# A change to a kernel

A Trainium2 kernel in raw Bass. Each change is traced through the code before it is run; then its result is given, and at the end why.

## The inputs

From the reference program:

~~~python
D_MODEL = 1024
BATCH = 1
SEQ = 256
DEPTH = 2
CHUNK = 64
HEAD_DIM = 64
SWA_HEADS = 8
SWA_KV_HEADS = 2
SWA_WINDOW = 128
WINDOW_CHUNKS = SWA_WINDOW // CHUNK
NUM_BUCKETS = 32
MAX_DISTANCE = 128
GLA_HEADS = 4
GLA_DK = 64
GLA_DV = 128
GLA_GATE_RANK = 16
GLA_GATE_TAU = 16.0
CONV_CH = 512
CONV_K = 3
BRANCH_WIDTH = 512
N_BRANCH = 3
MEM_LEN = 256
X_HEADS = 4
X_HEAD_DIM = D_MODEL // X_HEADS
DENSE_FF = 2816
N_EXPERTS = 8
TOP_K = 2
EXPERT_FF = 3584
MOE_BLOCK = 128
N_DENSE = (DEPTH + 1) // 2
N_MOE = DEPTH // 2
LN_EPS = 1e-5
DEEPNORM_ALPHA = (2 * DEPTH) ** 0.25
DEEPNORM_BETA = (8 * DEPTH) ** -0.25
IN_SPLITS = [SWA_HEADS * HEAD_DIM, SWA_KV_HEADS * HEAD_DIM, SWA_KV_HEADS * HEAD_DIM,
             GLA_HEADS * GLA_DK, GLA_HEADS * GLA_DK, GLA_HEADS * GLA_DV, GLA_HEADS * GLA_DV, GLA_GATE_RANK,
             CONV_CH, CONV_CH, CONV_CH,
             N_BRANCH * D_MODEL]
D_IN = sum(IN_SPLITS)
kernel_name = 'hybrid_gated_swa_gla_conv_moe_deepnorm'
~~~

The reference program's inputs, by name, type and shape:

~~~text
x: float32 [1, 256, 1024]
mem: float32 [1, 256, 1024]
w_in: float32 [2, 1024, 6928]
b_merge: float32 [2, 3, 1024]
attn_sink: float32 [2, 8]
rel_bias: float32 [32, 8]
w_alpha2: float32 [2, 16, 256]
b_alpha2: float32 [2, 256]
gla_gain: float32 [2, 512]
conv_w: float32 [2, 3, 512]
w_branch: float32 [2, 3, 512, 1024]
w_out: float32 [2, 1024, 1024]
ln1_g: float32 [2, 1024]
ln1_b: float32 [2, 1024]
w_xq: float32 [2, 1024, 1024]
w_xkv: float32 [2, 1024, 2048]
w_xo: float32 [2, 1024, 1024]
ln2_g: float32 [2, 1024]
ln2_b: float32 [2, 1024]
w_ff_gu: float32 [1, 1024, 5632]
w_ff_d: float32 [1, 2816, 1024]
w_router: float32 [1, 1024, 8]
b_router: float32 [1, 8]
w_e_gu: float32 [1, 8, 1024, 7168]
w_e_d: float32 [1, 8, 3584, 1024]
ln3_g: float32 [2, 1024]
ln3_b: float32 [2, 1024]
~~~

## The kernel

This version passes the check below. Parts that the changes do not touch are left out, as marked.

~~~python
from contextlib import ExitStack
import concourse.bass as bass
from concourse import mybir
F32 = mybir.dt.float32
F32R = mybir.dt.float32r
I32 = mybir.dt.int32
U32 = mybir.dt.uint32
ALU = mybir.AluOpType
ACT = mybir.ActivationFunctionType
AX = mybir.AxisListType
P = 128
DEPTH = 2
T = 256
TT = T // P
D = 1024
KD = D // P
CHUNK = 64
NC = T // CHUNK
BUCKETS = 32
SWA_HEADS = 8
PAIRS = 4
RANK = 16
BRANCH = 512
KB = BRANCH // P
FF = 2816
EXPERTS = 8
# ... lines 27 to 30 left out
REL = 192
UNIT = 2048
RAW = 6
SPLIT = 3
C_Q, C_K, C_V, C_BQ, C_BK, C_BV, C_BR, C_LR, C_CB, C_CC, C_CH, C_G = (
# ... lines 36 to 42 left out
class Plan:
    def __init__(self):
# ... lines 45 to 47 left out
        self.bank = {}
        self.before = {}
# ... lines 50 to 55 stand in the diff
            if banks is None:
# ... lines 57 to 62 left out
        self.bank[key] = got
    def unit(self, key, floats=UNIT, n=1, ring=0, banks=None):
        self.unit_no[key] = len(self.units)
        self.units.append((key, floats))
# ... lines 67 to 73 stand in the diff
        self.take(key, n, ring, banks)
# ... lines 75 to 83 stand in the diff
        p.unit((l, "bk"))
# ... lines 85 to 111 left out
        for half in range(2):
            for b in range(3):
                p.unit((l, "gate", half, b, 0))
# ... lines 115 to 128 stand in the diff
        p.unit((l, "xq", 2))
# ... lines 130 to 140 left out
        p.step((l, "xo", 3))
# ... lines 142 to 148 stand in the diff
                p.unit((l, "fu", n))
            for n in range(FF // 256):
                last = n == FF // 256 - 1
                p.unit((l, "fd", n), n=0)
                if n == 0:
                    p.take((l, "ffn"), 4, 4)
# ... lines 155 to 161 stand in the diff
    if not first:
# ... lines 163 to 187 left out
def hybrid_layers(nc, t, scratch, out):
    dense = plan_dense()
# ... lines 190 to 195 left out
    U0 = len(dense.units)
    S0 = route.steps
    ctx = ExitStack()
    with ctx:
        KIB = 1024
        base = (nc.sbuf_base + 63) // 64 * 64
        def at(name, shape, dt, off):
            return nc.alloc_sbuf_tensor_at(name, shape, dt, offset=base + int(off))
        def sem(name):
            return ctx.enter_context(nc.semaphore(name))
# ... lines 206 to 209 left out
        xT_hi = at("xT_hi", [P, KD, T], F32R, 104 * KIB)
        xT_lo = at("xT_lo", [P, KD, T], F32R, 112 * KIB)
# ... lines 212 to 217 stand in the diff
        cu = at("cu", [P, KB, T + 8], F32, A0 + 28 * KIB)
        cy = at("cy", [P, KB, T], F32, A0 + 33 * KIB)
        merged_hi = at("merged_hi", [P, KD, T], F32R, A0 + 24 * KIB)
        merged_lo = at("merged_lo", [P, KD, T], F32R, A0 + 32 * KIB)
# ... lines 222 to 224 left out
        gates = at("gates", [P, 2, 4, T], F32, A0 + 40 * KIB)
# ... lines 226 to 233 left out
        gla = at("gla", [P, TT, BRANCH], F32, A0 + 52.5 * KIB)
# ... lines 235 to 241 stand in the diff
        xprob = at("xprob", [P, 4, TT, T], F32, A0 + 48 * KIB)
# ... lines 243 to 248 stand in the diff
        hT_lo = at("hT_lo", [P, NF, T], F32R, A0 + 22 * KIB)
# ... lines 250 to 260 left out
        acc = at("acc", [P, TT, D], F32, 104 * KIB)
# ... lines 262 to 265 left out
        def small(name, shape, dt=F32):
            n = 1
            for s in shape[1:]:
                n *= s
            o = off[0]
            off[0] += (4 * n + 31) // 32 * 32
            return at(name, shape, dt, o)
        mats = small("mats", [P, 3, P])
        ident, later, earlier = (mats[:, i, :] for i in range(3))
        ones = small("ones", [P, P])
        ind = small("ind", [P, 4])
        bias = small("bias", [P, PAIRS, P])
# ... lines 278 to 284 stand in the diff
        w_rt_lo = small("w_rt_lo", [P, KD, EXPERTS], F32R)
# ... lines 286 to 290 left out
# ... lines 291 to 297 stand in the diff
# ... lines 298 to 319 left out
        onehot = at("onehot", [BUCKETS, REL], F32, A0)
        table = at("table", [BUCKETS, SWA_HEADS], F32, A0 + 1 * KIB)
        diag = at("diag", [SWA_HEADS, REL], F32, A0 + 2 * KIB)
        iota = at("iota", [P, P], F32, 118 * KIB)
        iota8 = at("iota8", [P, EXPERTS], F32, 118.5 * KIB)
        bank = [ctx.enter_context(nc.psum_tensor(f"bank{i}", [P, 512], F32)) for i in range(8)]
# ... lines 326 to 329 left out
        step_done = sem("step_done")
        drained = [sem(f"drained{i}") for i in range(8)]
# ... lines 332 to 338 stand in the diff
        gain_loaded = sem("gain_loaded")
        zeroed = sem("zeroed")
        ln_loaded = sem("ln_loaded")
# ... lines 342 to 354 left out
        yb_ready = sem("yb_ready")
        state_ready = sem("state_ready")
        y_ready = sem("y_ready")
        gate_used = sem("gate_used")
        sum_ready = sem("sum_ready")
        var_ready = sem("var_ready")
# ... lines 361 to 366 stand in the diff
# ... lines 367 to 377 left out
        router_ready = sem("router_ready")
        picked_ready = sem("picked_ready")
# ... lines 380 to 385 stand in the diff
                return unit_done, dense.unit_no[key] + 1
            return step_done, dense.step_no[key] + 1
# ... lines 388 to 432 left out
        for i, (key, _) in enumerate(dense.units):
# ... lines 434 to 437 left out
        def _(sp):
# ... lines 439 to 477 left out
            sp.wait_ge(routed, 1)
            over = sp.value_load(ovi[0:1, 0:1], min_val=0, max_val=OVER)
            with sp.If(over > 0):
                with sp.Fori(0, OVER) as m:
# ... lines 482 to 488 stand in the diff
        def _(pool):
            links = [0]
            def link(ins):
                links[0] += 1
                ins.then_inc(pool_link, 1)
# ... lines 494 to 503 stand in the diff
# ... lines 504 to 513 left out
            pool.dma_start(scratch.rearrange("(h i r) -> h i r", h=SWA_HEADS, i=CHUNK),
                           diag[:, :].unsqueeze(1).to_broadcast((SWA_HEADS, CHUNK, REL))).then_inc(bias_out, 16)
            pool.wait_ge(bias_out, 16)
            for g in range(2):
                src = bass.AP(scratch.tensor, scratch.offset + 4 * g * CHUNK * REL + CHUNK - 1,
                              [[REL - 1, CHUNK], [CHUNK * REL, PAIRS], [1, P]])
                load(bias[64 * g:64 * g + 64, :, :], src, bias_loaded)
# ... lines 521 to 560 stand in the diff
                links[0] += 1
                ins.then_inc(act_link, 1)
                act.wait_ge(act_link, links[0])
            def round_until(n):
                for u in range(split[0], min(n, U0)):
                    act.wait_ge(raw_loaded[u % RAW], raw_target[u])
                    if u >= SPLIT:
                        act.wait_ge(unit_done, u - SPLIT + 1)
                    f = dense.units[u][1]
                    act.activation(w_hi[:, u % SPLIT, 0:f], raw[:, u % RAW, 0:f], ACT.Copy).then_inc(hi_ready, 1)
                split[0] = max(split[0], n)
            def ready(key):
                round_until(dense.before[key] + SPLIT)
                act.wait_ge(*product(key))
            def done(ins, key, i=0):
# ... lines 576 to 591 stand in the diff
                    ready((l, "q", n))
                    src = pb((l, "q", n))[:, :].rearrange("p (t c i) -> p t c i", t=2, c=NC)
                    act.activation(q_bd[0:64, 2 * n:2 * n + 2, :, 0:64], src[0:64], ACT.Copy, scale=CHUNK ** -0.5)
                    done(act.activation(q_bd[64:P, 2 * n:2 * n + 2, :, 64:P], src[64:P], ACT.Copy,
                                        scale=CHUNK ** -0.5), (l, "q", n))
                ready((l, "bv", 0))
                done(act.activation(bv[:, :, 0:256], pb((l, "bv", 0))[:, :], ACT.Copy), (l, "bv", 0))
                ready((l, "z"))
                link(act.activation(kdec[:, 0, :, :], pb((l, "z"))[:, :], ACT.Abs))
                link(act.activation(kdec[:, 0, :, :], kdec[:, 0, :, :], ACT.Exp, scale=-1.0))
                act.activation(log_a[:, :, :], kdec[:, 0, :, :], ACT.Ln, bias=1.0).then_inc(log1p_ready, 1)
# ... lines 603 to 629 left out
                for half in range(2):
                    for b in range(3):
                        n = (l * 2 + half) * 3 + b
                        if n % 6 >= 2 or l:
                            act.wait_ge(gate_used, n - 1)
                        for i in range(2):
                            key = (l, "gate", half, b, i)
                            ready(key)
                            for j in range(2):
                                tile = b * KD + 4 * half + 2 * i + j
# ... lines 640 to 651 stand in the diff
# ... lines 652 to 675 left out
# ... lines 676 to 683 stand in the diff
                        if n >= 2:
# ... lines 685 to 692 stand in the diff
            def x_hi(r, use0):
                for i in range(2):
                    act.wait_ge(step_done, r)
                    act.activation(xe_hi[:, 4 * i:4 * i + 4, :], bank[i][:, :], ACT.Copy).then_inc(drained[i], 1)
# ... lines 697 to 734 left out
            for i in range(2):
                act.activation(xe_hi[:, 4 * i:4 * i + 4, :], bank[i][:, :], ACT.Copy).then_inc(drained[i], 1)
# ... lines 737 to 740 left out
# ... lines 741 to 747 stand in the diff
            links = [0]
            def link(ins):
                links[0] += 1
                ins.then_inc(dve_link, 1)
                dve.wait_ge(dve_link, links[0])
            def rest_until(n):
                for u in range(split[0], min(n, U0)):
                    dve.wait_ge(hi_ready, u + 1)
                    f = dense.units[u][1]
# ... lines 757 to 764 stand in the diff
            def pb(key, i=0):
                return bank[dense.bank[key][i][0]]
# ... lines 767 to 812 stand in the diff
# ... lines 813 to 950 left out
                done(dve.tensor_tensor(cy[:, 2:4, :], pb(key)[:, :].rearrange("p (c t) -> p c t", c=2), cy[:, 2:4, :],
                                       ALU.mult), key)
# ... lines 953 to 959 stand in the diff
                        key = (l, "branch", half, br_no)
# ... lines 961 to 965 left out
                        if br_no == 0:
# ... lines 967 to 970 left out
                            for i in range(2):
                                b, m = dense.bank[key][i]
# ... lines 973 to 1003 stand in the diff
                    dve.tensor_reduce(xmx[:, h, :], pb(key)[:, :].rearrange("p (t m) -> p t m", t=TT), AX.X, ALU.max,
                                      negate=True).then_inc(xmax_ready, 1)
                def xattn_prob(h):
                    dve.wait_ge(xexp_ready, 4 * l + h + 1)
                    link(dve.reciprocal(xrec[:, h, :], xsum[:, h, :]))
                    dve.sem_inc(drained[dense.bank[(l, "xs", h)][0][0]], 1)
# ... lines 1010 to 1024 left out
                xattn_max(3)
# ... lines 1026 to 1038 stand in the diff
                    b, m = dense.bank[(l, "fg", n)][0]
# ... lines 1040 to 1045 left out
                    src = fprod[:, n % 2, :].rearrange("p (k t) -> p k t", k=2)
# ... lines 1047 to 1062 stand in the diff
            dve.tensor_tensor(lg[:, :, :], bank[4][:, 0:TT * EXPERTS].rearrange("p (t e) -> p t e", t=TT),
                              b_rt[:, :].unsqueeze(1).to_broadcast((P, TT, EXPERTS)), ALU.add).then_inc(drained[4], 1)
# ... lines 1065 to 1175 left out
            with dve.If(over > 0):
                with dve.Fori(0, OVER) as m:
# ... lines 1178 to 1185 stand in the diff
                pe.matmul(dst, l_hi, r_hi, start=first, stop=False)
# ... lines 1187 to 1192 left out
            def begin(key):
# ... lines 1194 to 1196 left out
                hi, lo = weights(key)
# ... lines 1198 to 1219 stand in the diff
            def begin_step(key):
                await_banks(pe, dense.bank[key])
            def after(key, i=0):
                b, n = dense.bank[key][i]
                pe.wait_ge(drained[b], n + 1)
            def transposes(key, src, k0):
                begin_step(key)
                for k in range(2):
                    for i in range(TT):
# ... lines 1229 to 1249 stand in the diff
                    toks = slice(CHUNK * w, CHUNK * w + P)
                    for k in range(KD):
# ... lines 1252 to 1257 stand in the diff
                token_form((l, "bk"), xT_hi, xT_lo)
# ... lines 1259 to 1267 left out
                for c in range(NC):
# ... lines 1269 to 1273 left out
                    last.then_inc(step_done, 1)
# ... lines 1275 to 1280 stand in the diff
                    last = pe.matmul(dst, lrT[0:RANK + 1, P * i:P * i + P], alpha2[0:RANK + 1, l, :], start=True, stop=True)
                last.then_inc(step_done, 1)
# ... lines 1283 to 1345 left out
                for half in range(2):
                    for b in range(3):
# ... lines 1348 to 1351 left out
                        if half == 0 and b == 1:
# ... lines 1353 to 1374 stand in the diff
# ... lines 1375 to 1418 left out
                for h in range(4):
# ... lines 1420 to 1434 stand in the diff
                for n in range(FF // 256):
                    pe.wait_ge(h_ready, n + 1)
                    hi, lo = (w.rearrange("p (k n) -> p k n", k=2) for w in begin((l, "fd", n)))
                    for k in range(2):
                        kk = 2 * n + k
                        for i in range(TT):
                            toks = slice(P * i, P * i + P)
                            for h in range(2):
                                cols = slice(512 * h, 512 * h + 512)
# ... lines 1444 to 1452 stand in the diff
# ... lines 1453 to 1563 left out
    mats = np.stack([np.eye(P), (same & (n[:, None] > n[None, :])) / 16.0, n[:, None] < n[None, :]])
    ind = np.zeros((P, 4))
# ... lines 1566 to 1569 left out
    half, exact = BUCKETS // 2, BUCKETS // 4
# ... lines 1571 to 1573 left out
    onehot = np.zeros((BUCKETS, REL))
    onehot[bucket, np.arange(len(rel))] = 1.0
# ... lines 1576 to 1580 left out
def kernel(**inputs):
# ... lines 1582 to 1585 left out
# ... lines 1586 to 1591 stand in the diff
# ... lines 1592 to 1596 left out
~~~

## The check

Each version is built for the chip and then run in the instruction-level simulator with its race detector on. The run must end, and the outputs must be finite and agree with the reference within bounds. A version can fail by a data race, a semaphore race, a deadlock, NaN or inf, wrong values, a read of memory that it has not written, or a refusal by the build. The simulator fills memory that was never written with NaN and refuses most reads of bytes that still belong to an earlier tile.

## Change 1, to the kernel above

~~~diff
--- before.py
+++ after.py
@@ -50,6 +50,7 @@
         self.used = [0] * 8
         self.steps = 0
         self.ring = {0: 0, 4: 0}
+        self.rounded = {}
     def take(self, key, n, ring, banks=None):
         got = []
         for i in range(n):
@@ -67,7 +68,9 @@
         self.before[key] = len(self.units)
         if n:
             self.take(key, n, ring, banks)
-    def step(self, key, n=1, ring=4, banks=None):
+    def step(self, key, n=1, ring=4, banks=None, rounded=False):
+        if rounded:
+            self.rounded[key] = len(self.rounded) + 1
         self.step_no[key] = self.steps
         self.steps += 1
         self.before[key] = len(self.units)
@@ -75,9 +78,11 @@
 def plan_dense():
     p = Plan()
     for i in range(4):
-        p.step(("xT", 0, 0, i))
+        p.step(("xT", 0, 0, i), rounded=True)
     for l in range(DEPTH):
         p.unit((l, "kv"), n=2)
+        if l == 0:
+            p.step("bias")
         p.unit((l, "q", 0))
         p.unit((l, "q", 1))
         p.unit((l, "lr"), floats=KD * RANK)
@@ -115,14 +120,15 @@
                 p.unit((l, "gate", half, b, 1))
                 p.unit((l, "branch", half, b), n=2)
         for n in range(4):
+            p.step((l, "memT", n), rounded=True)
+        for n in range(4):
             p.unit((l, "out", n))
-            p.step((l, "memT", n))
         for n in range(4):
             p.unit((l, "xk", n))
+        for i in range(4):
+            p.step(("xT", l, 1, i), rounded=True)
         for n in range(4):
             p.unit((l, "xv", n))
-        for i in range(4):
-            p.step(("xT", l, 1, i))
         p.unit((l, "xq", 0))
         p.unit((l, "xq", 1))
         p.step((l, "xs", 0))
@@ -142,7 +148,7 @@
         for n in range(4):
             p.unit((l, "xw", n))
         for i in range(4):
-            p.step(("xT", l, 2, i))
+            p.step(("xT", l, 2, i), rounded=True)
         if l == 0:
             for n in range(FF // 256):
                 p.unit((l, "fg", n))
@@ -155,7 +161,7 @@
             p.unit_no[(l, "ffn")] = p.unit_no[(l, "fd", FF // 256 - 1)]
             p.before[(l, "ffn")] = len(p.units)
             for i in range(4):
-                p.step(("xT", 1, 0, i))
+                p.step(("xT", 1, 0, i), rounded=True)
     return p
 def plan_expert(first):
     p = Plan()
@@ -212,6 +218,7 @@
         A0 = 120 * KIB
         y_hi = at("y_hi", [P, 3, KB, T], F32R, A0)
         y_lo = at("y_lo", [P, 3, KB, T], F32R, A0 + 12 * KIB)
+        gain = at("gain", [P, BRANCH], F32, A0 + 20 * KIB)
         q_bd = at("q_bd", [P, PAIRS, NC, P], F32, A0 + 24 * KIB)
         prob = at("prob", [P, NC, PAIRS, P], F32, A0 + 32 * KIB)
         cc = at("cc", [P, KB, T], F32, A0 + 24 * KIB)
@@ -235,7 +242,7 @@
         msum = at("msum", [P, 4, T], F32, A0 + 64.5 * KIB)
         memT_hi = at("memT_hi", [P, KD, T], F32R, A0)
         memT_lo = at("memT_lo", [P, KD, T], F32R, A0 + 8 * KIB)
-        mem_tok = at("mem_tok", [P, TT, D], F32, A0 + 16 * KIB)
+        mem_tok = at("mem_tok", [P, TT, D], F32, A0 + 48 * KIB)
         xkT = at("xkT", [P, KD, T], F32, A0 + 24 * KIB)
         xv = at("xv", [P, TT, D], F32, A0 + 32 * KIB)
         xqT = at("xqT", [P, KD, T], F32, A0 + 40 * KIB)
@@ -243,6 +250,7 @@
         xprobT = at("xprobT", [P, 4, TT, T], F32, A0 + 64 * KIB)
         xoT_hi = at("xoT_hi", [P, KD, T], F32R, A0)
         xoT_lo = at("xoT_lo", [P, KD, T], F32R, A0 + 8 * KIB)
+        xn = at("xn", [P, 2, T], F32, A0 + 54 * KIB)
         ln_gb = at("ln_gb", [P, 2, D], F32, A0 + 56 * KIB)
         NF = FF // P
         hT_hi = at("hT_hi", [P, NF, T], F32R, A0)
@@ -278,7 +286,6 @@
         sink = small("sink", [P, DEPTH, PAIRS])
         w_conv = small("w_conv", [P, DEPTH, 3, KB])
         b_gate = small("b_gate", [P, DEPTH, 3 * KD])
-        gain = small("gain", [P, BRANCH])
         alpha2 = small("alpha2", [P, DEPTH, T])
         w_rt = small("w_rt", [P, KD, EXPERTS])
         w_rt_hi = small("w_rt_hi", [P, KD, EXPERTS], F32R)
@@ -291,7 +298,8 @@
         sk = small("sk", [P, NC, PAIRS])
         dec = small("dec", [P, 2, NC])
         ms = small("ms", [P, TT, 4])
-        stats = small("stats", [P, TT, 2, 6])
+        ln_f = small("ln_f", [P, 2, 3 * DEPTH, KD])
+        stats = small("stats", [P, TT, 4, 6])
         mv = small("mv", [P, TT, 2])
         rstd = small("rstd", [P, TT])
         nmr = small("nmr", [P, TT])
@@ -332,7 +340,7 @@
         x_loaded = sem("x_loaded")
         const_loaded = sem("const_loaded")
         bias_in = sem("bias_in")
-        bias_mm = sem("bias_mm")
+        mats_loaded = sem("mats_loaded")
         bias_diag = sem("bias_diag")
         bias_out = sem("bias_out")
         bias_loaded = sem("bias_loaded")
@@ -361,6 +369,9 @@
         sqrt_ready = sem("sqrt_ready")
         scale_ready = sem("scale_ready")
         act_normed = sem("act_normed")
+        dve_normed = sem("dve_normed")
+        rounded = sem("rounded")
+        merged_ready = sem("merged_ready")
         ln_dve = sem("ln_dve")
         ln_pool = sem("ln_pool")
         xmax_ready = sem("xmax_ready")
@@ -380,6 +391,7 @@
         routed = sem("routed")
         xtok_ready = sem("xtok_ready")
         out_sent = sem("out_sent")
+        CONSTS = 16 * 12
         block = ctx.enter_context(nc.Block())
         def product(key):
             if key in dense.unit_no:
@@ -482,7 +494,7 @@
                     e = sp.value_load(ovi[0:1, bass.ds(m + 1, 1)], min_val=0, max_val=EXPERTS - 1)
                     expert(m + EXPERTS, e)
             for i in range(TT):
-                sp.wait_ge(ln_dve if i == 0 else ln_pool, 3 * DEPTH)
+                sp.wait_ge(*((ln_dve, 1) if i == 0 else (ln_pool, 3 * DEPTH)))
                 sp.dma_start(out[0, i * P:(i + 1) * P, :], x[:, i, :]).then_inc(out_sent, 16)
             sp.wait_ge(out_sent, 16 * TT)
         @block.gpsimd
@@ -494,10 +506,10 @@
                 pool.wait_ge(pool_link, links[0])
             def load(dst, src, s=const_loaded):
                 pool.dma_start(dst, src).then_inc(s, 16)
-            load(mats[:, :, :], t["c_mats"].rearrange("i p n -> p i n"))
-            load(ind[:, :], t["c_ind"])
             load(table[:, :], t["rel_bias"], bias_in)
             load(onehot[:, :], t["c_onehot"], bias_in)
+            load(ind[:, :], t["c_ind"])
+            load(ln_f[:, :, :, :].rearrange("p a n k -> p (a n k)"), t["ln_f"].rearrange("p a n k -> p (a n k)"))
             load(alpha2[0:RANK, :, :], t["w_alpha2"].rearrange("l r n -> r l n"))
             load(alpha2[RANK:RANK + 1, :, :], t["b_alpha2"].rearrange("(o l) n -> o l n", o=1))
             load(w_conv[:, :, :, :].rearrange("p l k c -> p (l k c)"),
@@ -521,40 +533,47 @@
             def zero_offdiagonal(l):
                 if l:
                     pool.wait_ge(*product(("xT", 1, 0, 0)))
-                else:
-                    pool.wait_ge(bias_mm, 1)
                 link(pool.memset(q_bd[0:64, :, :, 64:P].rearrange("p a b n -> p (a b) n"), 0.0))
                 link(pool.memset(q_bd[64:P, :, :, 0:64].rearrange("p a b n -> p (a b) n"), 0.0))
                 link(pool.memset(state[0:64, :, :, P:T].rearrange("p a b n -> p (a b) n"), 0.0))
                 pool.memset(state[64:P, :, :, 0:P].rearrange("p a b n -> p (a b) n"), 0.0).then_inc(zeroed, 1)
                 pool.wait_ge(zeroed, l + 2)
-            def layer_norm(n, g, b, l, free):
-                pool.wait_ge(*free)
-                pool.dma_start(ln_gb[:, 0, :], g[l:l + 1, :].to_broadcast((P, D))).then_inc(ln_loaded, 16)
-                pool.dma_start(ln_gb[:, 1, :], b[l:l + 1, :].to_broadcast((P, D))).then_inc(ln_loaded, 16)
+            def load_gains(n):
+                l, w = divmod(n, 3)
+                for i, v in enumerate((f"ln{w + 1}_g", f"ln{w + 1}_b")):
+                    pool.dma_start(ln_gb[:, i, :], t[v][l:l + 1, :].to_broadcast((P, D))).then_inc(ln_loaded, 16)
+            def gain_and_bias(i):
+                link(pool.tensor_tensor(x[:, i, :], x[:, i, :], ln_gb[:, 0, :], ALU.mult))
+                return pool.tensor_tensor(x[:, i, :], x[:, i, :], ln_gb[:, 1, :], ALU.add)
+            def layer_norm(n, transposed):
+                load_gains(n)
                 pool.wait_ge(ln_loaded, 32 * (n + 1))
-                pool.wait_ge(act_normed, n + 1)
-                link(pool.tensor_tensor(x[:, 1, :], x[:, 1, :], ln_gb[:, 0, :], ALU.mult))
-                pool.tensor_tensor(x[:, 1, :], x[:, 1, :], ln_gb[:, 1, :], ALU.add).then_inc(ln_pool, 1)
+                pool.wait_ge(*product(transposed + (3,)))
+                link(gain_and_bias(0))
+                gain_and_bias(1).then_inc(ln_pool, 1)
                 pool.wait_ge(ln_pool, n + 1)
             for l in range(DEPTH):
+                zero_offdiagonal(l)
+                load(gain[:, :], t["gla_gain"][l:l + 1, :].to_broadcast((P, BRANCH)), gain_loaded)
                 if l:
-                    pool.wait_ge(yb_ready, 1)
-                load(gain[:, :], t["gla_gain"][l:l + 1, :].to_broadcast((P, BRANCH)), gain_loaded)
-                zero_offdiagonal(l)
-                pool.wait_ge(*product((l, "branch", 1, 2)))
+                    layer_norm(2, ("xT", 1, 0))
+                pool.wait_ge(*product((l, "ybT", 1)))
                 pool.dma_start(mem_tok[:, :, :], t["mem"].rearrange("o (t p) d -> p (o t) d", p=P))\
                     .then_inc(mem_loaded, 16)
-                layer_norm(3 * l, t["ln1_g"], t["ln1_b"], l, product((l, "branch", 1, 2)))
-                layer_norm(3 * l + 1, t["ln2_g"], t["ln2_b"], l, (ln_dve, 3 * l + 1))
-                if l == 0:
-                    layer_norm(2, t["ln3_g"], t["ln3_b"], l, (ln_dve, 2))
+                pool.wait_ge(*product((l, "branch", 1, 2)))
+                layer_norm(3 * l, ("xT", l, 1))
+                layer_norm(3 * l + 1, ("xT", l, 2))
             pool.wait_ge(step_done, route.step_no["logits"] + 1)
             load(iota[:, :], t["c_iota"][0:1, :].to_broadcast((P, P)), late_loaded)
             load(iota8[:, :], t["c_iota"][0:1, 0:EXPERTS].to_broadcast((P, EXPERTS)), late_loaded)
-            layer_norm(5, t["ln3_g"], t["ln3_b"], 1, (ln_dve, 5))
+            load_gains(3 * DEPTH - 1)
+            pool.wait_ge(ln_loaded, 32 * 3 * DEPTH)
+            pool.wait_ge(act_normed, 6 * DEPTH)
+            gain_and_bias(1).then_inc(ln_pool, 1)
+            pool.wait_ge(ln_pool, 3 * DEPTH)
         @block.scalar
         def _(act):
+            act.dma_start(mats[:, :, :], t["c_mats"].rearrange("i p n -> p i n")).then_inc(mats_loaded, 16)
             split = [0]
             links = [0]
             def link(ins):
@@ -576,16 +595,31 @@
                 ins.then_inc(drained[dense.bank[key][i][0]], 1)
             def pb(key, i=0):
                 return bank[dense.bank[key][i][0]]
-            def normalize(n):
+            def normalize(n, src=x):
                 act.wait_ge(var_ready, n + 1)
                 act.activation(rstd[:, :], nmr[:, :], ACT.Sqrt).then_inc(sqrt_ready, 1)
                 act.wait_ge(scale_ready, n + 1)
-                act.activation(x[:, 1, :], x[:, 1, :], ACT.Identity, scale=rstd[:, 1:2], bias=nmr[:, 1:2])\
-                   .then_inc(act_normed, 1)
+                for h in range(2):
+                    cols = slice(512 * h, 512 * h + 512)
+                    act.activation(x[:, 1, cols], src[:, 1, cols], ACT.Identity, scale=rstd[:, 1:2], bias=nmr[:, 1:2])\
+                       .then_inc(act_normed, 1)
+            def round_product(key, dst, n=None, ahead=SPLIT):
+                round_until(dense.before[key] + ahead)
+                act.wait_ge(*product(key))
+                src = pb(key)[:, :].rearrange("p (k t) -> p k t", k=2)
+                i = key[-1]
+                if n is None:
+                    act.activation(dst[:, 2 * i:2 * i + 2, :], src, ACT.Copy).then_inc(rounded, 1)
+                    return
+                for k in range(2 * i, 2 * i + 2):
+                    ins = act.activation(dst[:, k, :], src[:, k - 2 * i, :], ACT.Identity, scale=ln_f[:, 0, n, k:k + 1],
+                                         bias=ln_f[:, 1, n, k:k + 1])
+                ins.then_inc(rounded, 1)
+            for i in range(4):
+                round_product(("xT", 0, 0, i), xT_hi, ahead=2)
+            act.wait_ge(const_loaded, CONSTS)
             for l in range(DEPTH):
                 ready((l, "kv"))
-                if l == 0:
-                    act.wait_ge(bias_mm, 1)
                 done(act.activation(vwin[:, :, :], pb((l, "kv"), 1)[:, 0:3 * P], ACT.Copy), (l, "kv"), 1)
                 act.wait_ge(zeroed, l + 2)
                 for n in range(2):
@@ -640,12 +674,15 @@
                                 ins = act.activation(gates[:, n % 2, 2 * i + j, :], pb(key)[:, T * j:T * j + T],
                                                      ACT.Sigmoid, bias=b_gate[:, l, tile:tile + 1])
                             done(ins, key)
-                round_until(dense.before[(l, "memT", 3)] + SPLIT)
+                for n in range(4):
+                    round_product((l, "memT", n), memT_hi)
+                round_until(dense.before[(l, "out", 3)] + SPLIT)
+                normalize(3 * l)
                 for n in range(4):
                     ready((l, "xk", n))
                     done(act.activation(xkT[:, 2 * n:2 * n + 2, :], pb((l, "xk", n))[:, :], ACT.Copy), (l, "xk", n))
-                    if n == 1:
-                        normalize(3 * l)
+                for i in range(4):
+                    round_product(("xT", l, 1, i), xT_hi, 3 * l)
                 for n in range(4):
                     ready((l, "xv", n))
                     done(act.activation(xv[:, :, 256 * n:256 * n + 256], pb((l, "xv", n))[:, :], ACT.Copy), (l, "xv", n))
@@ -676,8 +713,10 @@
                 xattn_scores(3)
                 xattn_probT(2)
                 xattn_probT(3)
-                round_until(dense.before[(l, "xw", 3)] + SPLIT)
+                round_until(dense.before[(l, "xw", 3)] + 2)
                 normalize(3 * l + 1)
+                for i in range(4):
+                    round_product(("xT", l, 2, i), xT_hi, 3 * l + 1, ahead=2)
                 if l == 0:
                     for n in range(FF // 256):
                         ready((l, "fg", n))
@@ -685,8 +724,11 @@
                             act.wait_ge(h_ready, n - 1)
                         done(act.activation(fsilu[:, n % 2, :], pb((l, "fg", n))[:, :], ACT.Silu)
                              , (l, "fg", n))
-                    round_until(dense.before[(l, "ffn")] + SPLIT)
+                    round_until(dense.before[(l, "ffn")] + 2)
                     normalize(2)
+                    for i in range(4):
+                        round_product(("xT", 1, 0, i), xT_hi, 2, ahead=2)
+            round_until(U0)
             act.wait_ge(top_ready, 1)
             act.activation(wts[:, :, 1], wts[:, :, 1], ACT.Exp).then_inc(exp_top, 1)
             HF = FF // 256
@@ -741,7 +783,7 @@
             with act.If(over > 0):
                 with act.Fori(0, OVER) as m:
                     expert(m + EXPERTS)
-            normalize(5)
+            normalize(5, acc)
         @block.vector
         def _(dve):
             split = [0]
@@ -757,8 +799,8 @@
                     dve.tensor_tensor(w_lo[:, u % SPLIT, 0:f], raw[:, u % RAW, 0:f],
                                       w_hi[:, u % SPLIT, 0:f].bitcast(F32), ALU.subtract).then_inc(lo_ready, 1)
                 split[0] = max(split[0], n)
-            def ready(key):
-                rest_until(dense.before[key] + SPLIT)
+            def ready(key, ahead=SPLIT):
+                rest_until(dense.before[key] + ahead)
                 dve.wait_ge(*product(key))
             def done(ins, key, i=0):
                 ins.then_inc(drained[dense.bank[key][i][0]], 1)
@@ -767,46 +809,68 @@
             def split_to(hi, lo, src):
                 link(dve.tensor_copy(hi, src))
                 return dve.tensor_tensor(lo, src, hi.bitcast(F32), ALU.subtract)
-            def feature_split(l, w):
+            def rest_of(key, hi, lo, ahead=SPLIT):
+                ready(key, ahead)
+                dve.wait_ge(rounded, dense.rounded[key])
+                i = key[-1]
+                done(dve.tensor_tensor(lo[:, 2 * i:2 * i + 2, :], pb(key)[:, :].rearrange("p (k t) -> p k t", k=2),
+                                       hi[:, 2 * i:2 * i + 2, :].bitcast(F32), ALU.subtract), key)
+            def normalized_rests(l, w, n, ahead=SPLIT):
                 for i in range(4):
                     key = ("xT", l, w, i)
-                    ready(key)
+                    ready(key, ahead)
                     src = pb(key)[:, :].rearrange("p (k t) -> p k t", k=2)
-                    done(split_to(xT_hi[:, 2 * i:2 * i + 2, :], xT_lo[:, 2 * i:2 * i + 2, :], src), key)
-            def layer_norm(n, src):
+                    for k in range(2):
+                        kk = 2 * i + k
+                        ins = dve.tensor_scalar(xn[:, k, :], src[:, k, :], ln_f[:, 0, n, kk:kk + 1],
+                                                ln_f[:, 1, n, kk:kk + 1], ALU.mult, ALU.add)
+                    link(ins)
+                    dve.wait_ge(rounded, dense.rounded[key])
+                    done(dve.tensor_tensor(xT_lo[:, 2 * i:2 * i + 2, :], xn[:, :, :],
+                                           xT_hi[:, 2 * i:2 * i + 2, :].bitcast(F32), ALU.subtract), key)
+                    b, m = dense.bank[key][0]
+                    dve.wait_ge(drained[b], m + 1)
+            def layer_norm(n, parts, src=x):
                 for i in range(TT):
-                    for h in range(2):
-                        link(dve.bn_stats(stats[:, i, h, :], src[:, i, 512 * h:512 * h + 512]))
-                for i in range(TT):
-                    link(dve.bn_aggr(mv[:, i, :], stats[:, i, :, :].rearrange("p a b -> p (a b)")))
+                    ins = dve.bn_aggr(mv[:, i, :], stats[:, i, 0:parts, :].rearrange("p a b -> p (a b)"))
+                link(ins)
                 dve.tensor_scalar(nmr[:, :], mv[:, :, 1], LN_EPS, None, ALU.add).then_inc(var_ready, 1)
                 dve.wait_ge(sqrt_ready, n + 1)
                 link(dve.reciprocal(rstd[:, :], rstd[:, :]))
                 dve.scalar_tensor_tensor(out=nmr[:, :], in0=mv[:, :, 0], scalar=-1.0, in1=rstd[:, :],
                                          op0=ALU.mult, op1=ALU.mult).then_inc(scale_ready, 1)
-                link(dve.tensor_scalar(x[:, 0, :], src[:, 0, :], mv[:, 0, 0:1], rstd[:, 0:1], ALU.subtract, ALU.mult))
-                dve.wait_ge(ln_loaded, 32 * (n + 1))
-                link(dve.tensor_tensor(x[:, 0, :], x[:, 0, :], ln_gb[:, 0, :], ALU.mult))
-                dve.tensor_tensor(x[:, 0, :], x[:, 0, :], ln_gb[:, 1, :], ALU.add).then_inc(ln_dve, 1)
-            def add_residual(key, n):
-                ready(key)
+                for h in range(2):
+                    cols = slice(512 * h, 512 * h + 512)
+                    dve.tensor_scalar(x[:, 0, cols], src[:, 0, cols], mv[:, 0, 0:1], rstd[:, 0:1], ALU.subtract, ALU.mult)\
+                       .then_inc(dve_normed, 1)
+            def add_residual(key, n, ahead=SPLIT):
+                ready(key, ahead)
                 dst = x[:, :, 256 * n:256 * n + 256]
                 done(dve.scalar_tensor_tensor(out=dst, in0=dst, scalar=ALPHA,
                                               in1=pb(key)[:, :].rearrange("p (t n) -> p t n", t=TT),
                                               op0=ALU.mult, op1=ALU.add), key)
+                b, m = dense.bank[key][0]
+                dve.wait_ge(drained[b], m + 1)
+                for i in range(TT):
+                    ins = dve.bn_stats(stats[:, i, n, :], x[:, i, 256 * n:256 * n + 256])
+                link(ins)
             link(dve.memset(lrT[0:32, :], 1.0))
-            dve.wait_ge(bias_mm, 1)
-            dve.tensor_copy(diag[:, :], bank[7][0:SWA_HEADS, 0:REL]).then_inc(bias_diag, 1)
-            feature_split(0, 0)
-            dve.wait_ge(const_loaded, 16 * 12)
-            dve.wait_ge(zeroed, 1)
-            link(dve.tensor_copy(w_rt_hi[:, :, :], w_rt[:, :, :]))
-            dve.tensor_tensor(w_rt_lo[:, :, :], w_rt[:, :, :], w_rt_hi[:, :, :].bitcast(F32), ALU.subtract)\
-               .then_inc(router_ready, 1)
+            for i in range(4):
+                rest_of(("xT", 0, 0, i), xT_hi, xT_lo, ahead=2)
             for l in range(DEPTH):
                 key = (l, "kv")
                 ready(key)
                 done(dve.tensor_copy(kT[:, :], pb(key)[:, 0:T]), key)
+                if l == 0:
+                    ready("bias")
+                    done(dve.tensor_copy(diag[:, :], pb("bias")[0:SWA_HEADS, 0:REL]), "bias")
+                    b, m = dense.bank["bias"][0]
+                    dve.wait_ge(drained[b], m + 1)
+                    dve.sem_inc(bias_diag, 1)
+                    dve.wait_ge(const_loaded, CONSTS)
+                    link(dve.tensor_copy(w_rt_hi[:, :, :], w_rt[:, :, :]))
+                    dve.tensor_tensor(w_rt_lo[:, :, :], w_rt[:, :, :], w_rt_hi[:, :, :].bitcast(F32), ALU.subtract)\
+                       .then_inc(router_ready, 1)
                 key = (l, "lr")
                 ready(key)
                 done(dve.tensor_copy(lr[:, :, :], pb(key)[:, 0:TT * RANK].rearrange("p (t r) -> p t r", t=TT)), key)
@@ -953,7 +1017,7 @@
                 b, n = dense.bank[key][0]
                 dve.wait_ge(drained[b], n + 1)
                 split_to(y_hi[:, 2, :, :], y_lo[:, 2, :, :], cy[:, :, :]).then_inc(y_ready, 1)
-                dve.wait_ge(y_ready, 3 * l + 1)
+                dve.wait_ge(y_ready, l + 1)
                 for half in range(2):
                     for br_no in range(3):
                         n = (l * 2 + half) * 3 + br_no
@@ -973,31 +1037,28 @@
                                 dve.wait_ge(drained[b], m + 1)
                             dve.sem_inc(gate_used, 1)
                             continue
-                        g = gates[:, n % 2, :, :]
                         for i in range(2):
-                            gi = gates[:, n % 2, 2 * i:2 * i + 2, :]
-                            done(dve.tensor_tensor(gi, pb(key, i)[:, :].rearrange("p (c t) -> p c t", c=2), gi, ALU.mult),
+                            g = gates[:, n % 2, 2 * i:2 * i + 2, :]
+                            m_i = msum[:, 2 * i:2 * i + 2, :]
+                            done(dve.tensor_tensor(g, pb(key, i)[:, :].rearrange("p (c t) -> p c t", c=2), g, ALU.mult),
                                  key, i)
-                        for i in range(2):
                             b, m = dense.bank[key][i]
                             dve.wait_ge(drained[b], m + 1)
-                        dve.tensor_tensor(msum[:, :, :], msum[:, :, :], g, ALU.add).then_inc(gate_used, 1)
-                        dve.wait_ge(gate_used, n + 1)
-                    split_to(merged_hi[:, 4 * half:4 * half + 4, :], merged_lo[:, 4 * half:4 * half + 4, :], msum[:, :, :])\
-                        .then_inc(y_ready, 1)
-                    dve.wait_ge(y_ready, 3 * l + 2 + half)
+                            link(dve.tensor_tensor(m_i, m_i, g, ALU.add))
+                            if br_no == 2:
+                                k = 4 * half + 2 * i
+                                split_to(merged_hi[:, k:k + 2, :], merged_lo[:, k:k + 2, :], m_i).then_inc(merged_ready, 1)
+                                dve.wait_ge(merged_ready, 4 * l + 2 * half + i + 1)
+                        dve.sem_inc(gate_used, 1)
+                for n in range(4):
+                    rest_of((l, "memT", n), memT_hi, memT_lo)
+                if l:
+                    dve.wait_ge(ln_pool, 3)
                 for n in range(4):
                     add_residual((l, "out", n), n)
-                    key = (l, "memT", n)
-                    ready(key)
-                    done(split_to(memT_hi[:, 2 * n:2 * n + 2, :], memT_lo[:, 2 * n:2 * n + 2, :],
-                                  pb(key)[:, :].rearrange("p (k t) -> p k t", k=2)), key)
-                rest_until(dense.before[(l, "xk", 1)] + SPLIT)
-                b, n = dense.bank[(l, "out", 3)][0]
-                dve.wait_ge(drained[b], n + 1)
-                layer_norm(3 * l, x)
+                layer_norm(3 * l, 4)
+                normalized_rests(l, 1, 3 * l)
                 rest_until(dense.before[(l, "xv", 3)] + SPLIT)
-                feature_split(l, 1)
                 def xattn_max(h):
                     key = (l, "xs", h)
                     ready(key)
@@ -1026,13 +1087,11 @@
                 xattn_prob(3)
                 for h in range(1, 4):
                     xattn_out(h)
+                dve.wait_ge(ln_pool, 3 * l + 1)
                 for n in range(4):
-                    add_residual((l, "xw", n), n)
-                b, n = dense.bank[(l, "xw", 3)][0]
-                dve.wait_ge(drained[b], n + 1)
-                rest_until(dense.before[("xT", l, 2, 3)] + SPLIT)
-                layer_norm(3 * l + 1, x)
-                feature_split(l, 2)
+                    add_residual((l, "xw", n), n, ahead=2 if n == 3 else SPLIT)
+                layer_norm(3 * l + 1, 4)
+                normalized_rests(l, 2, 3 * l + 1, ahead=2)
                 if l:
                     continue
                 for n in range(FF // 256):
@@ -1047,16 +1106,20 @@
                     split_to(hT_hi[:, 2 * n:2 * n + 2, :], hT_lo[:, 2 * n:2 * n + 2, :], src).then_inc(h_ready, 1)
                     dve.wait_ge(h_ready, n + 1)
                 key = (l, "ffn")
-                ready(key)
+                ready(key, 2)
+                dve.wait_ge(ln_pool, 2)
                 for i in range(TT):
                     for h in range(2):
                         dst = x[:, i, 512 * h:512 * h + 512]
                         done(dve.scalar_tensor_tensor(out=dst, in0=dst, scalar=ALPHA, in1=pb(key, 2 * i + h)[:, :],
                                                       op0=ALU.mult, op1=ALU.add), key, 2 * i + h)
-                for b, n in dense.bank[key]:
-                    dve.wait_ge(drained[b], n + 1)
-                layer_norm(2, x)
-                feature_split(1, 0)
+                        b, n = dense.bank[key][2 * i + h]
+                        dve.wait_ge(drained[b], n + 1)
+                        ins = dve.bn_stats(stats[:, i, h, :], dst)
+                link(ins)
+                layer_norm(2, 2)
+                normalized_rests(1, 0, 2, ahead=2)
+            rest_until(U0)
             dve.wait_ge(ln_pool, 3 * DEPTH - 1)
             split_to(xtok_hi[:, :, :], xtok_lo[:, :, :], x[:, :, :]).then_inc(xtok_ready, 1)
             dve.wait_ge(step_done, route.step_no["logits"] + 1)
@@ -1178,8 +1241,15 @@
                     expert(m + EXPERTS)
             dve.drain().then_inc(sum_ready, 1)
             dve.wait_ge(sum_ready, 1)
-            link(dve.tensor_copy(x[:, :, :], acc[:, :, :]))
-            layer_norm(5, x)
+            for i in range(TT):
+                for h in range(2):
+                    ins = dve.bn_stats(stats[:, i, h, :], acc[:, i, 512 * h:512 * h + 512])
+            link(ins)
+            layer_norm(5, 2, acc)
+            dve.wait_ge(dve_normed, 6 * DEPTH)
+            dve.wait_ge(ln_loaded, 32 * 3 * DEPTH)
+            link(dve.tensor_tensor(x[:, 0, :], x[:, 0, :], ln_gb[:, 0, :], ALU.mult))
+            dve.tensor_tensor(x[:, 0, :], x[:, 0, :], ln_gb[:, 1, :], ALU.add).then_inc(ln_dve, 1)
         @block.tensor
         def _(pe):
             def product3(dst, l_hi, l_lo, r_hi, r_lo, first, last):
@@ -1198,22 +1268,26 @@
                 return hi, lo
             def pb(key, i=0):
                 return bank[dense.bank[key][i][0]]
-            def feature_form(key, a_hi, a_lo, kt=KD, tiles=2):
+            def feature_form(key, a_hi, a_lo, kt=KD, tiles=2, by_tile=None):
                 hi, lo = begin(key)
                 hi, lo = (w.rearrange("p (k n) -> p k n", k=kt) for w in (hi, lo))
                 for n in range(tiles):
                     dst = pb(key, n // 2)[:, T * (n % 2):T * (n % 2) + T]
                     for k in range(kt):
+                        if by_tile and n == 0 and k % 2 == 0:
+                            by_tile(k // 2)
                         wh, wl = hi[:, k, P * n:P * n + P], lo[:, k, P * n:P * n + P]
                         last = product3(dst, wh, wl, a_hi[:, k, :], a_lo[:, k, :], k == 0, k == kt - 1)
                 last.then_inc(unit_done, 1)
-            def token_form(key, a_hi, a_lo):
+            def token_form(key, a_hi, a_lo, by_tile=None):
                 hi, lo = (w.rearrange("p (k n) -> p k n", k=KD) for w in begin(key))
                 cols = hi.shape[2]
                 for i in range(TT):
                     dst = pb(key)[:, cols * i:cols * i + cols]
                     for k in range(KD):
                         toks = slice(P * i, P * i + P)
+                        if by_tile and i == 0 and k % 2 == 0:
+                            by_tile(k // 2)
                         last = product3(dst, a_hi[:, k, toks], a_lo[:, k, toks], hi[:, k, :], lo[:, k, :],
                                         k == 0, k == KD - 1)
                 last.then_inc(unit_done, 1)
@@ -1229,21 +1303,21 @@
                         last = pe.transpose(pb(key)[:, T * k + P * i:T * k + P * i + P],
                                             src[:, i, P * (k0 + k):P * (k0 + k) + P], ident)
                 last.then_inc(step_done, 1)
-            def x_to_features(l, w):
+            def x_to_features(l, w, n=None):
                 for i in range(4):
+                    if n is not None and i % 2 == 0:
+                        pe.wait_ge(dve_normed, 2 * n + i // 2 + 1)
+                        pe.wait_ge(act_normed, 2 * n + i // 2 + 1)
                     transposes(("xT", l, w, i), x, 2 * i)
-            pe.wait_ge(bias_in, 32)
-            pe.matmul(bank[7][0:SWA_HEADS, 0:REL], table[:, :], onehot[:, :], start=True, stop=True).then_inc(bias_mm, 1)
-            pe.wait_ge(bias_diag, 1)
             pe.wait_ge(x_loaded, 16)
-            pe.wait_ge(const_loaded, 16 * 12)
+            pe.wait_ge(mats_loaded, 16)
             x_to_features(0, 0)
             for l in range(DEPTH):
-                for i in range(4):
-                    after(("xT", l, 0, i))
                 key = (l, "kv")
                 hi, lo = (w.rearrange("p (k n) -> p k n", k=KD) for w in begin(key))
                 for k in range(KD):
+                    if k % 2 == 0:
+                        after(("xT", l, 0, k // 2))
                     product3(pb(key)[:, 0:T], hi[:, k, 0:P], lo[:, k, 0:P], xT_hi[:, k, :], xT_lo[:, k, :],
                              k == 0, k == KD - 1)
                 for w in range(3):
@@ -1252,6 +1326,11 @@
                         last = product3(pb(key, 1)[:, P * w:P * w + P], xT_hi[:, k, toks], xT_lo[:, k, toks],
                                         hi[:, k, P:2 * P], lo[:, k, P:2 * P], k == 0, k == KD - 1)
                 last.then_inc(unit_done, 1)
+                if l == 0:
+                    begin_step("bias")
+                    pe.wait_ge(bias_in, 32)
+                    pe.matmul(pb("bias")[0:SWA_HEADS, 0:REL], table[:, :], onehot[:, :], start=True, stop=True)\
+                      .then_inc(step_done, 1)
                 feature_form((l, "q", 0), xT_hi, xT_lo)
                 feature_form((l, "q", 1), xT_hi, xT_lo)
                 token_form((l, "lr"), xT_hi, xT_lo)
@@ -1275,6 +1354,7 @@
                 token_form((l, "bv", 0), xT_hi, xT_lo)
                 key = (l, "z")
                 begin_step(key)
+                pe.wait_ge(const_loaded, CONSTS)
                 after((l, "lrT"))
                 for i in range(TT):
                     dst = pb(key)[:, T * i:T * i + T]
@@ -1353,22 +1433,19 @@
                             after((l, "ybT", 0))
                             after((l, "ybT", 1))
                         if half == 0 and b == 2:
-                            pe.wait_ge(y_ready, 3 * l + 1)
+                            pe.wait_ge(y_ready, l + 1)
                         feature_form((l, "branch", half, b), y_hi[:, b], y_lo[:, b], kt=KB, tiles=4)
-                pe.wait_ge(y_ready, 3 * l + 3)
                 pe.wait_ge(mem_loaded, 16 * (l + 1))
                 for n in range(4):
-                    token_form((l, "out", n), merged_hi, merged_lo)
                     transposes((l, "memT", n), mem_tok, 2 * n)
                 for n in range(4):
-                    after((l, "memT", n))
+                    token_form((l, "out", n), merged_hi, merged_lo,
+                               (lambda k: pe.wait_ge(merged_ready, 4 * l + k + 1)) if n == 0 else None)
                 for n in range(4):
-                    feature_form((l, "xk", n), memT_hi, memT_lo)
+                    feature_form((l, "xk", n), memT_hi, memT_lo, by_tile=(lambda k: after((l, "memT", k))) if n == 0 else None)
+                x_to_features(l, 1, 3 * l)
                 for n in range(4):
                     token_form((l, "xv", n), memT_hi, memT_lo)
-                pe.wait_ge(ln_dve, 3 * l + 1)
-                pe.wait_ge(ln_pool, 3 * l + 1)
-                x_to_features(l, 1)
                 for i in range(4):
                     after(("xT", l, 1, i))
                 def xattn_scores(h):
@@ -1420,15 +1497,13 @@
                     after((l, "xo", h))
                 for n in range(4):
                     token_form((l, "xw", n), xoT_hi, xoT_lo)
-                pe.wait_ge(ln_dve, 3 * l + 2)
-                pe.wait_ge(ln_pool, 3 * l + 2)
-                x_to_features(l, 2)
-                for i in range(4):
-                    after(("xT", l, 2, i))
+                x_to_features(l, 2, 3 * l + 1)
                 if l:
+                    for i in range(4):
+                        after(("xT", l, 2, i))
                     continue
                 for n in range(FF // 256):
-                    feature_form((l, "fg", n), xT_hi, xT_lo)
+                    feature_form((l, "fg", n), xT_hi, xT_lo, by_tile=(lambda k: after(("xT", l, 2, k))) if n == 0 else None)
                     feature_form((l, "fu", n), xT_hi, xT_lo)
                 key = (l, "ffn")
                 await_banks(pe, dense.bank[key])
@@ -1444,9 +1519,7 @@
                                 last = product3(pb(key, 2 * i + h)[:, :], hT_hi[:, kk, toks], hT_lo[:, kk, toks],
                                                 hi[:, k, cols], lo[:, k, cols], kk == 0, kk == NF - 1)
                     last.then_inc(unit_done, 1)
-                pe.wait_ge(ln_dve, 3)
-                pe.wait_ge(ln_pool, 3)
-                x_to_features(1, 0)
+                x_to_features(1, 0, 2)
             b, n = route.bank["logits"][0]
             pe.wait_ge(drained[b], n)
             pe.wait_ge(router_ready, 1)
@@ -1586,6 +1659,8 @@
     arrays = {name: np.ascontiguousarray(inputs[name]) for name in _INS}
     arrays["conv_w"] = np.ascontiguousarray(arrays["conv_w"].reshape(DEPTH, 3, KB, P).transpose(3, 0, 1, 2))
     arrays["b_merge"] = np.ascontiguousarray(arrays["b_merge"].reshape(DEPTH, 3 * KD, P).transpose(2, 0, 1))
+    arrays["ln_f"] = np.ascontiguousarray(np.stack([
+        np.stack([arrays[f"ln{w}_{v}"] for w in (1, 2, 3)], 1).reshape(3 * DEPTH, KD, P) for v in "gb"]).transpose(3, 0, 1, 2))
     arrays.update(shape_constants())
     t = {name: nc.dram_tensor(name, a.shape, mybir.dt.from_np(a.dtype), kind="ExternalInput").ap()
          for name, a in arrays.items()}
~~~

### Trace

1. Hunks in order.
 - Plan: `rounded` numbering; a "bias" step after kv; memT moved before out; xT(l,1) moved before xv.
 - Layout: `gain` to A0+20K, `mem_tok` to A0+48K, `xn` at A0+54K; new `ln_f`; wider `stats`.
 - Semaphores: `bias_mm` gone; `mats_loaded`, `dve_normed`, `rounded`, `merged_ready` new.
 - SP: the row 0 output waits `ln_dve` 1.
 - Pool: gain and bias of each norm become a late Pool job on `x`; `layer_norm(2)` moves into layer 1; the `gain` and `mem_tok` loads move.
 - ACT: loads `mats`, rounds the hi parts, normalizes in halves.
 - DVE: `rest_of`, `normalized_rests`, statistics inside the residual add, per-tile merging.
 - PE: waits per tile, the bias matmul after kv.
 - Host: `ln_f` array.

2. Does the start deadlock? ACT rounds units 0 and 1 (`ahead=2`), then xT tiles, with `rounded` 1..4. DVE `rest_of` waits the same numbers. PE kv follows `after(("xT", 0, 0, k // 2))`. "bias" wraps ring 4 after xT has used 4..7, so it waits for one drain of bank 4, which `rest_of` gives. DVE `ready("bias")` needs `hi_ready` up to before=1 plus 3, which is 4. ACT gives units 2 and 3 after `act.wait_ge(const_loaded, CONSTS)`; unit 3 needs kv done. The twelve constant loads lose `mats` and gain `ln_f`, so the count holds at 12. Whether all are issued before Pool's wait on `bias_diag` lies in left-out lines; nothing printed shows a cycle.

3. Who covers the dropped `bias_mm` waits? Pool copies `diag` to `scratch` and waits `bias_out` before `zero_offdiagonal(0)`. The copy needs `bias_diag`, incremented after the bias matmul is drained, though the wait itself is in the gap. The wait in `zero_offdiagonal` adds nothing beyond that.

4. Is `ln_f` legal and loaded? 2·6·8·4 = 384 bytes; `[P, 1]` fp32 slices on ACT and DVE. ACT waits CONSTS before layer 0; DVE waits it after "bias". `gain` gives back 2048 bytes of the small area. Four `bn_stats` groups of 256 give 24 values per token tile; `layer_norm(2, 2)` takes the first two of 512. Both fit.

5. Are the `rounded` numbers consistent? xT(0,0) 1..4, memT(0) 5..8, xT(0,1) 9..12, xT(0,2) 13..16, xT(1,0) 17..20. ACT issues in that order. In `rest_of` and `normalized_rests` the DVE waits the number before it drains the bank, so the ACT read of the same bank precedes reuse by PE. The earlier ACT read and DVE read of one bank may overlap only in `normalized_rests`: DVE reads `src` into `xn` after `ready(key)`, while ACT `round_product` reads the same `pb(key)` after the same product. Nothing orders these two reads. The Trainium skill's PSUM page says that any two different engines on one bank × quadrant at once collide, reads against reads included. In `rest_of`, DVE waits `rounded` first, so it is clean; in `normalized_rests` the wait comes after the two `tensor_scalar` reads.

6. Trip l=0, w=1, i=0, n=0. PE finishes the four transposes and increments `step_done`. ACT leaves `act.wait_ge(*product(key))` and activates on `src[:, 0, :]`, then `src[:, 1, :]`. DVE leaves `dve.wait_ge(*product(key))` inside `ready` and reads `src[:, 0, :]` and `src[:, 1, :]` into `xn`. Both use `dense.bank[key][0]`, the same bank and all 128 partitions. `link(ins)` and the `rounded` wait come only after those reads. The same holds for i=1..3, for w=2, and for xT(1,0). Both engines can be idle at the product, so the overlap is real and not only formal.

7. Normalization order. ACT and DVE write halves of `x`; PE waits 2n+1 at i=0 and 2n+2 at i=2, and those transposes read columns 0..511 and 512..1023. For n=2 that is 5 and 6. Pool changes `x` after `product(transposed + (3,))`, and DVE waits `ln_pool` 1, 2, 3, 4 before the next residual add. The last split waits 5. All close.

8. `merged_ready`: layer 1 gives 4·1+2·half+i+1, so 5..8; PE waits 4l+k+1 for k=0..3. Here `y_ready` becomes l+1. Both agree.

9. Weight lookahead. After out 3, ACT rounds through out3+3, needing out 3 done; DVE `add_residual` matches it. After xw 3, ACT uses 2; DVE at xw 2 already reached the same unit. No cycle appears.

10. `gain` at 20..22K lies in `y_lo[:, 2]` (20..24K), written from `cy` late. In layer 1 its load follows product xT(1,0,0), so the `hT_hi` reads (0..22K) are over. `mem_tok` is 48..56K, and `gates` end at 48K; what other scratch lies there is partly in left-out lines. `xn` at 54..56K follows the memT transposes and precedes xprob's first write through `after(("xT", l, 1, i))`.

11. `ln_gb` is 56..64K. `gla` is 52.5K plus 2·512·4 bytes, ending at 56.5K, so `gla[:, 1, 384:512]` shares bytes with `ln_gb[:, 0, 0:128]`. `layer_norm(2, ("xT", 1, 0))` now runs while PE already runs layer 1. Which wait keeps layer 1's `gla` write behind Pool's reads? `zeroed` is raised before, the `gain` load is issued before, and the printed DVE wait `dve.wait_ge(ln_pool, 3)` stands only before the out residual. PE's old `pe.wait_ge(ln_pool, 3)` is gone. No printed line orders them: a second data race, though the `gla` writer itself is left out. Other layer-1 buffers in 56.5..64K are left out too.

12. The end: DVE waits `dve_normed` 12 and `ln_loaded` 192 (32·6); Pool waits `act_normed` 12. Counts: six norms of two halves each. SP waits `ln_dve` 1 and `ln_pool` 6. Fine.

13. Weighing. Two independent unordered pairs stand: the ACT and DVE reads of one PSUM bank in `normalized_rests`, met first in layer 0, and `ln_gb` against `gla` in layer 1. Whether the detector counts read against read decides only the first; the second involves writes to SBUF. Deadlock through the unseen constant loads ranks below. The forecast is a data race.

Verdict before the run: it fails with a data race (chance of passing: 22 in 100).

### Result

The version failed with a data race.

~~~text
PsumBankConflict: PSUM bank conflict (core 0): DVE READ(bank5) and the earlier Activation READ(bank5) both use PSUM bank 5, partitions 0-31, and nothing orders them: the earlier instruction is Activation instruction #113 and engine DVE is only synchronized with Activation instructions through #110.
Prior Instruction I-1557 : ACT Activation out=[dt.float32r@xT_hi_53_set+256:[[2048, 128], [1, 256]]] in=[dt.float32@bank5_set+256:[[512, 128], [1, 256]], dt.float32@ln_f_127_set+49:[[96, 128], [1, 1]], dt.float32@ln_f_127_set+1:[[96, 128], [1, 1]], 0] func=ActivationFunctionType.Identity  update:S[rounded]++1
Current Instruction I-3207 : DVE TensorScalarPtr wait:S[step_done]>=34 out=[dt.float32@xn_89_set:[[512, 128], [1, 256]]] in=[dt.float32@bank5_set:[[512, 128], [1, 256]], dt.float32@ln_f_127_set:[[96, 128], [1, 1]], dt.float32@ln_f_127_set+48:[[96, 128], [1, 1]]] op0=AluOpType.mult reverse0=False op1=AluOpType.add reverse1=False apply_transpose=False is_tensor_scalar_addr=False is_scalar_tensor_tensor=False is_tensor_tensor_scan=False negate_second_output=False 
~~~

## Trying a fix

Steps 5 and 6 found it: instruction I-1557 is `round_product` reading bank5, and I-3207 is `normalized_rests`, holding only `step_done` >= 34. The `rounded` wait must precede DVE's reads. Step 11's unordered `ln_gb` reads are mended too, by finishing `layer_norm(2)` before `zeroed` rises.

~~~diff
--- before.py
+++ after.py
@@ -554,8 +554,8 @@
                 pool.wait_ge(ln_pool, n + 1)
             for l in range(DEPTH):
+                if l:
+                    layer_norm(2, ("xT", 1, 0))
                 zero_offdiagonal(l)
                 load(gain[:, :], t["gla_gain"][l:l + 1, :].to_broadcast((P, BRANCH)), gain_loaded)
-                if l:
-                    layer_norm(2, ("xT", 1, 0))
                 pool.wait_ge(*product((l, "ybT", 1)))
                 pool.dma_start(mem_tok[:, :, :], t["mem"].rearrange("o (t p) d -> p (o t) d", p=P))\
@@ -821,4 +821,5 @@
                     ready(key, ahead)
                     src = pb(key)[:, :].rearrange("p (k t) -> p k t", k=2)
+                    dve.wait_ge(rounded, dense.rounded[key])
                     for k in range(2):
                         kk = 2 * i + k
@@ -826,5 +827,4 @@
                                                 ln_f[:, 1, n, kk:kk + 1], ALU.mult, ALU.add)
                     link(ins)
-                    dve.wait_ge(rounded, dense.rounded[key])
                     done(dve.tensor_tensor(xT_lo[:, 2 * i:2 * i + 2, :], xn[:, :, :],
                                            xT_hi[:, 2 * i:2 * i + 2, :].bitcast(F32), ALU.subtract), key)
~~~

ACT raises `rounded` on its second read, so DVE touches the bank only afterwards; ACT never waits on those DVE reads, so no cycle arises. In layer 1 ACT's `zeroed` wait now follows Pool's `ln_gb` reads, and the GLA products likely follow ACT. The gains load before xT(1,0,0), as in the version before the change. The risk left is a left-out buffer in 56..64K, written before the `zeroed` wait. Chance of passing: 72 in 100.

The patched version passed the check.

The run bears out the `rounded` wait as the cure: ACT's two reads now precede DVE's; the patched version was not run on a chip. It gives up the overlap of both reads, and Pool's layer-1 zeroing now comes after `layer_norm(2)` and so after the product of `("xT", 1, 0, 3)`, where it waited only for that of `("xT", 1, 0, 0)`. The first hunk, which moves `layer_norm(2)`, is a guess at a left-out `gla` writer and was not tested alone. "ACT never waits on those DVE reads" is false: ACT waits for layer 1's `kv` product, and that product waits for their drains. ACT has raised `rounded` for those tiles by then, so no cycle follows.

## Why change 1 failed

The deciding rule is in the message and in the Trainium skill's PSUM page: two engines may not use one bank and quadrant at once, disjoint columns included. Before the change only DVE read these products, in `feature_split`. The fault is real on a chip too, wherever the reads overlap in time: that page measured colliding ScalarE and VectorE reads as error 1004, the readers mostly getting wrong data.

The trace in hindsight. Steps 5 and 6 decided it, with the right function, engines and first tile. The result settles step 13's doubt: read against read does count. Step 1 is wrong in saying that the gain and bias of each norm become a Pool job: in the last norm DVE still applies them to `x[:, 0, :]`.

Step 11's second race, `gla` against `ln_gb` at 56..56.5K, was not shown by a run: the failing run stopped in layer 0, and the patched version moves `layer_norm(2)` ahead of layer 1's zeroing. It rests on a `gla` writer in left-out lines. Steps 2 and 3 also leaned on the unseen `bias_diag` wait, and step 10 left other scratch at 48..56K open; the patched version ran to its end without a complaint about either.

To carry over. When a change lets two of TensorE, ScalarE and VectorE use the same quadrant of one PSUM bank, reads included, check that waits order the later engine's first access there after the earlier engine's last, and not merely its use of the other engine's result.
